# A change to a kernel

A Trainium2 kernel in raw Bass. Each change is traced through the code before it is run; then its result is given, and at the end why.

## The inputs

From the reference program:

~~~python
D_MODEL = 1024
BATCH = 1
SEQ = 512
DEPTH = 1
ATT_PATTERNS = ((128, 1), (512, 4), (2048, 16))
ATT_GROUPS = len(ATT_PATTERNS)
ATT_HEADS = 8
ATT_HEAD_DIM = 64
ATT_WIDTH = ATT_HEADS * ATT_HEAD_DIM
ATT_BLOCK = 128
RWKV_WIDTH = D_MODEL
RWKV_HEAD_DIM = 64
RWKV_HEADS = RWKV_WIDTH // RWKV_HEAD_DIM
DECAY_LORA = 64
AAA_LORA = 64
GATE_LORA = 160
D_FF = 2816
CONV_WIDTH = 3
N_BRANCHES = 2
ATT_IN = ATT_GROUPS * 3 * ATT_WIDTH
RWKV_IN = 3 * RWKV_WIDTH + DECAY_LORA + AAA_LORA + GATE_LORA
GATE_IN = N_BRANCHES * D_MODEL
N_IN = ATT_IN + RWKV_IN + GATE_IN
RMS_EPS = 1e-6
GN_EPS = 64e-5
CHUNK = 64
Q_BLOCK = 128
MLA_HEADS = 8
MLA_NOPE = 64
MLA_ROPE = 32
MLA_QK = MLA_NOPE + MLA_ROPE
MLA_V = 64
Q_LORA = 256
KV_LORA = 128
ROPE_BASE = 10000.0
CA_HEADS = 8
CA_HEAD_DIM = 64
LEFT_CHUNKS = 8
BAND = (LEFT_CHUNKS + 1) * CHUNK
MAX_REL = 256
MLA_WIDTH = MLA_HEADS * MLA_V
CA_WIDTH = CA_HEADS * CA_HEAD_DIM
N_GROUPS = 4
EXPERTS_PER_GROUP = 8
TOP_K = 2
EXPERT_FF = 256
def setup_inputs(seed=0):
    out = dict(first_inputs(seed))
    for name, value in second_inputs(seed + 1).items():
        if name != "x":
            out[name + "_2"] = value
    return out
def setup_inputs(seed=0):
    import zlib
    import numpy as np
    out = dict(_drawn_inputs(seed))
    spreads = {}
    factors = {'norm1_w': 2.967,
     'b_gate': 4.536,
     'w2': 7.34,
     'a0': 4.233,
     'k_k': 4.53,
     'k_a': 3.9,
     'lnx_w': 4.505,
     'lnx_b': 7.19,
     'conv_b': 3.769,
     'g_mix_2': 4.79,
     'g_q_2': 8.0,
     'g_kv_2': 8.0,
     'b_rg_2': 18.691,
     'b_re_2': 17.972,
     'g_final_2': 7.793,
     'g_ffn_2': 5.404}
    for name, (base, spread) in spreads.items():
        noise = np.random.default_rng([zlib.crc32(name.encode()), seed]).standard_normal(out[name].shape)
        drawn = base * np.exp(spread * noise) if base else spread * noise
        out[name] = __import__('jax').numpy.asarray(drawn.astype(out[name].dtype))
    for name, factor in factors.items():
        out[name] = (out[name] * factor).astype(out[name].dtype)
    return out
~~~

## The kernel

This version passes the check below. Parts that the changes do not touch are left out, as marked.

~~~python
from contextlib import ExitStack
import numpy as np
import concourse.bass as bass
from concourse import mybir
F32 = mybir.dt.float32
F32R = mybir.dt.float32r
I32 = mybir.dt.int32
ACT = mybir.ActivationFunctionType
ALU = mybir.AluOpType
AX = mybir.AxisListType
P = 128
T = 512
D = 1024
KT = D // P
R = 4
SLOT = 2048
# ... lines 17 to 23 left out
SLOTS = 64
# ... lines 25 to 94 left out
def job_made(quad, name, part):
    return quad * NJOBS + JOB_AT[name, part] + 1
def job_bank(name, part):
    return 4 + 2 * (JOB_AT[name, part] % 2)
def job_emptied(quad, i):
    engine = JOBS[i][2]
    return engine, quad * PER_QUAD[engine] + sum(who == engine for _, _, who in JOBS[:i + 1])
class Link:
    def __init__(self, eng, sem):
        self.eng, self.sem, self.n, self.off = eng, sem, 0, 0
# ... lines 105 to 110 left out
def build(nc, a, stop=99):
    with ExitStack() as ctx:
# ... lines 113 to 116 left out
        def sem(name):
            return ctx.enter_context(nc.semaphore(name))
# ... lines 119 to 124 left out
        arena = sb("arena", [P, 37888])
        ps = ctx.enter_context(nc.psum_tensor("ps", [P, 8, 512], F32))
        def area(at, *dims):
            n = int(np.prod(dims))
            v = arena[:, at:at + n]
            if len(dims) == 1:
                return v
            if len(dims) == 2:
                return v.rearrange("p (a b) -> p a b", b=dims[1])
            return v.rearrange("p (a b c) -> p a b c", b=dims[1], c=dims[2])
# ... lines 135 to 208 left out
        H3_PIECES = [(hT[:, k, :], H3_HIGH[:, k, :], H_LOW[:, k, :]) for k in range(KT)]
        OB_PIECES = [(OB[:, k, :], OB_HIGH[:, k, :], OB_LOW[:, k, :]) for k in range(4)]
        M2_PIECES = [(merged2[:, k, :], M2_HIGH[:, k, :], M2_LOW[:, k, :]) for k in range(KT)]
        PIECE_AT = {"OA": 0, "H3": 4, "OB": 12, "M2": 16}
        def out_weight(i):
            m = FIRST["mla_out"] + 4 + i
            size = SLOT // 2 if i < 4 or (i < 12 and i % 2 == 1) else SLOT
            high = OUT_W_HIGH[i % 2 + (2 if i >= 4 else 0)]
            return m, high[:, 0:size], ring[:, m % R, 0:size], W_LOW[:, m % R, 0:size]
        H4_HIGH, H4_LOW = [rounded("h4_" + n, offset_of["arena"] + at * 4, KT, T) for n, at in (("high", 6656), ("low", 10752))]
        IN2_W_HIGH = [rounded(f"in2_w_high_{i}", offset_of["arena"] + at * 4, SLOT)[:, :] for i, at in enumerate((14848, 28672))]
        def in2_weight(i):
            m = FIRST["in2"] + i
            size = SLOT // 2 if i == 2 else SLOT
            return m, IN2_W_HIGH[i % 2][:, 0:size], ring[:, m % R, 0:size], W_LOW[:, m % R, 0:size]
        H2T = area(4096, 4, D)
        H2_HIGH = rounded("h2_high", offset_of["hT"], 4, D)
        H2_LOW = rounded("h2_low", offset_of["arena"] + 4096 * 4, 4, D)
        PICKS = rounded("picks", offset_of["arena"] + 10240 * 4, 2, 4, 2 * SLOTS)
        XE = area(8192, 2, 8, 2 * SLOTS)
        SG, MH, MHT = area(11264, 256), area(11520, 256), area(11776, 2, 2 * SLOTS)
        YO = area(12288, 2, D)
        WR, BRT = area(12288, KT, 36), area(12576, 36)
        RL, LOGITS = area(12672, 4, 36), area(8192, T)
        rt_ = [area(12832 + 160 * i, 160) for i in range(12)]
        C2S = small[:, 88:96]
        mod2 = small[:, 96:144]
        rt_e = area(14880, 20)
        MCON = area(14912, 224)
        BEF, SLOT_NO, ROWS = MCON[:, 0:128], MCON[:, 128:192], MCON[:, 192:224]
        SEL, F1, F2 = [area(15136 + 128 * i_, 4, 32) for i_ in range(3)]
        RK, RM = area(15520, 4, 32), area(15648, 4, 34)
        NRD, SINK = area(15844, 4), area(15848, 12)
        IDX = area(15796, 8).bitcast(mybir.dt.uint32)
        WGT, ROW0, RANK2, RANK_IN, WGT_IN = [area(15804 + 8 * i_, 8) for i_ in range(5)]
        GY, GX = area(16384, 8, D), area(24576, 4, D)
        EXPERT_W = [ring[:, (FIRST["moe"] + i) % R, :] for i in range(R)] + [area(28672 + i * SLOT, SLOT) for i in range(2)]
        SECOND_W = [area(at + i * SLOT, SLOT) for at, count in ((16384, 4), (32768, 2)) for i in range(count)]
        EPSC, GNC, ZERO, ONE, ZSINK = [small[:, i:i + 1] for i in range(5)]
        NM, DEN = [small[:, at:at + 4].rearrange("p (a b) -> p a b", b=2) for at in (6, 10)]
        RD = small[:, 14:16]
        PK = small[:, 144:160].rearrange("p (a b c) -> p a b c", b=2, c=4)
        OMU, OKA, GAIN = small[:, 20:47], small[:, 48:56], small[:, 56:64]
        PLS = [small[:, 64:72], small[:, 72:80]]
        ZERO8 = small[:, 80:88]
        RSTD = sb("rstd", [P, T])[:, :]
        full = [sem(f"full{i}") for i in range(R)]
        half_done = sem("half_done")
        freed = {"A": sem("freed_by_act"), "D": sem("freed_by_dve")}
        act_link, dve_link, pool_link = sem("act_link"), sem("dve_link"), sem("pool_link")
        got_const, got_x, got_lora, got_g2, got_masks, got_x1 = [sem(n) for n in (
            "got_const", "got_x", "got_lora", "got_g2", "got_masks", "got_x1")]
        squared, summed, rooted, normed = sem("squared"), sem("summed"), sem("rooted"), sem("normed")
        first_full = [sem(f"first_block_loaded_{i}") for i in range(8 - FIRST_ON_PE)]
        first_summed, first_columned, first_scaled = sem("first_summed"), sem("first_columns_made"), sem("first_scaled")
        consts_made, columned = sem("consts_made"), sem("columns_made")
        ada_full, ada_used = [sem("ada_even_loaded"), sem("ada_odd_loaded")], sem("ada_used")
        scaled = sem("scaled")
        logged = sem("logarithm_made")
        lora_ready = sem("lora_ready")
        made = sem("made")
        emptA, emptD = sem("emptied_by_act"), sem("emptied_by_dve")
        chan, cum, decay, maskp = sem("chan_ready"), sem("cum_ready"), sem("decay_ready"), sem("masked_by_pool")
        stepped, state_ready = sem("stepped"), sem("state_ready")
        y_made, mean_made, var_made, g_made = sem("y_made"), sem("mean_made"), sem("var_made"), sem("g_made")
        y_added, centred, y_sq, y_root, y_final = [sem(n) for n in (
            "y_added", "centred", "y_squared", "y_rooted", "y_final")]
        wo_high, wo_low, merged_high, merged_low = [sem(n) for n in (
            "w_o_high_made", "w_o_low_made", "merged_high_made", "merged_low_made")]
        out_w_high, out_w_low, piece_high, piece_low = [sem(n) for n in (
            "out_weights_high", "out_weights_low", "piece_high_made", "piece_low_made")]
        in2_w_high, in2_w_low, h4_high = [sem(n) for n in ("in2_weights_high", "in2_weights_low", "h4_high_made")]
        gate_ready, lat_gate = sem("gate_ready"), sem("latent_gate_ready")
        scored, masked, peaked, probbed, turned, turnedS, weighed, outed, diag_made = [sem(n) for n in (
            "scored", "masked", "peaked", "probbed", "turned", "turned_copied", "weighed", "outed", "diagonal_made")]
        squares_added = sem("squares_added")
        ADDED_AT = {1: 0, 2: KT - 1, 4: 2 * (KT - 1)}
        norm_scaled, norm_applied = sem("norm_scaled"), sem("norm_applied")
        SCALED_AT, APPLIED_AT = {1: 0, 3: 8, 4: 16}, {1: 0, 2: 8, 3: 16, 4: 24}
        h_high, w_high, w_low = [sem(n) for n in ("h_high_made", "weights_high_made", "weights_low_made")]
        h1_high, h1_low, w_split, w1_high = [sem(n) for n in ("h1_high_made", "h1_low_made", "weights_split", "weights_cast")]
        convd, silud, hidd = sem("conv_scaled"), sem("silu_ready"), sem("hidden_ready")
        silu_c, got_bias, got_pos, got_router = sem("silu_c"), sem("got_bias"), sem("got_positions"), sem("got_router")
        bias_row, bias_out = sem("bias_row"), sem("bias_out")
        lat_sq, lat_sum, lat_root, lat_ready = [sem("latent_" + n) for n in ("squared", "summed", "rooted", "ready")]
        angled, rotated, band_ready = sem("angled"), sem("sines"), sem("band_ready")
        h2_high, h2_low = sem("h2_high_made"), sem("h2_low_made")
        logits_copied, logits_turned = sem("logits_copied"), sem("logits_turned")
        routed, route_exp, h2_made, h2_ready, selected, ranked, counted, rounds_ready, indexed = [sem(n) for n in (
            "logits_made", "route_exp", "h2_made", "h2_ready", "selected", "ranked", "counted", "rounds_ready", "indexed")]
        gu_done, down_made, placed, gathered, xe_ready, silu_m, mhid = [sem(n) for n in (
            "gate_up_done", "down_made", "placed", "gathered", "tokens_ready", "moe_silu", "moe_hidden")]
        expert_full = [sem("expert_" + n) for n in ("gate_even", "gate_odd", "up_even", "up_odd", "down_even", "down_odd")]
        second_full = [sem("second_" + n) for n in ("gate_even", "gate_odd", "up_even", "up_odd", "down_even", "down_odd")]
        hid_turned, hid_ready = sem("moe_hidden_turned"), sem("moe_hidden_ready")
# ... lines 304 to 309 stand in the diff
        out_scaled = sem("out_scaled")
        stored = sem("stored")
        HALVES = {"lora": (0, 3), "rkv": (0, 24), "rw_out": (8, 8), "qk": (12, 12), "v": (6, 6),
                  "at_gate": (8, 0), "at_out": (0, 8), "w_o": (0, 8), "up": (0, 44), "down": (0, 8),
                  "in2": (9, 8), "lat2": (14, 14), "mla_out": (8, 8), "band_out": (8, 8),
                  "w_out2": (0, 8), "moe": (0, 8)}
        BEFORE, na, nd = {}, 0, 0
        for ph, _k in PHASES:
            BEFORE[ph] = {"A": na, "D": nd}
            x_, y_ = HALVES.get(ph, (0, 0))
            na, nd = na + x_, nd + y_
        def full_value(m):
            up0, up1 = FIRST["up"], FIRST["up"] + 22
            ups = sum(1 for x in range(up0, min(m, up1 - 1) + 1) if x % R == m % R)
            return 16 * (m // R + 1 + ups)
        def drain_psum(pe, phase):
            for e in "AD":
                if BEFORE[phase][e]:
                    pe.wait_ge(freed[e], BEFORE[phase][e])
        def bc(v, n):
            return v.unsqueeze(2).broadcast_to([v.shape[0], v.shape[1], n])
        def rep(v, n):
            return v.unsqueeze(1).broadcast_to([v.shape[0], n, v.shape[1]])
        def chunks(v):
            return v.rearrange("p (c k) -> p c k", k=C)
        def chunks2(v):
            return v.rearrange("p s (c k) -> p s c k", k=C)
        def rep2(v):
            return v.unsqueeze(1).unsqueeze(1).broadcast_to([P, 2, 4, C])
# ... lines 339 to 343 left out
        def parts1(pair, i):
            qt, hp = pair
# ... lines 346 to 361 left out
        def parts_mla(pair, i):
            qt, hp = pair
# ... lines 364 to 368 left out
        def parts_band(pair, i):
            qt, hp = pair
# ... lines 371 to 382 left out
        def _(sp):
            for src, dst in ((a["consts"][:, 0:CONST_AT["near"][0]], const[:]), (a["cols"], cols[:])):
                sp.dma_start(dst, src).then_inc(got_const, 16)
            xv = a["x"].rearrange("(k p) t -> p k t", p=P)
            n = [0]
            def load(src, parts=P):
                m = n[0]
                n[0] += 1
                if m >= R:
                    sp.wait_ge(half_done, 2 * (m - R) + 2)
                size = src.shape[1] * src.shape[2]
                dst = ring[0:parts, m % R, 0:size].rearrange("p (k c) -> p k c", c=src.shape[2])
                sp.dma_start(dst, src).then_inc(full[m % R], 16)
            def wcols(w, c0, nc_=256):
                return w.rearrange("(k p) c -> p k c", p=P)[:, :, c0:c0 + nc_]
            def load_summed(i):
                sp.dma_start(FIRST_W[i], wcols(a["w_ada"], (FIRST_ON_PE + i) * 256)).then_inc(first_full[i], 16)
# ... lines 400 to 402 left out
            sp.dma_start(x_in, xv).then_inc(got_x, 16)
            for i in range(FIRST_ON_PE, len(FIRST_W)):
                load_summed(i)
            sp.dma_start(W2A2[0:64, :], a["w2"]).then_inc(got_lora, 16)
            sp.dma_start(W2A2[64:128, :], a["a2"]).then_inc(got_lora, 16)
            def load_ada(step):
                for i in ADA_STEPS[step]:
                    if i >= 2:
                        sp.wait_ge(ada_used, i - 1)
                    name, j = ("w_ada", 8 + i // 2) if i < 32 else ("w_ada_2", (i - 32) // 2)
                    rows = a[name].rearrange("(k p) c -> p k c", p=P)[:, i % 2 * 4:i % 2 * 4 + 4]
                    sp.dma_start(ADA_TILE[i % 2], rows[:, :, j * 256:j * 256 + 256]).then_inc(ada_full[i % 2], 16)
# ... lines 415 to 426 left out
            sp.wait_ge(made, 4 * NJOBS)
            sp.wait_ge(emptD, 4 * PER_QUAD["D"])
            sp.wait_ge(emptA, 4 * PER_QUAD["A"])
            sp.dma_start(G2[:, 0, :], a["g2"][0:128, :]).then_inc(got_g2, 16)
            sp.dma_start(G2[0:32, 1, :], a["g2"][128:160, :]).then_inc(got_g2, 16)
# ... lines 432 to 439 left out
            for i, c0 in enumerate(AFTER):
                load_ada(20 + i)
                load(wcols(a["w_in"], c0))
                if i == 3:
                    sp.wait_ge(half_done, 2 * FIRST["qk"])
                    sp.dma_start(masks, a["consts"][:, CONST_AT["near"][0]:CONST_AT["near"][0] + 1792]).then_inc(got_masks, 16)
# ... lines 446 to 449 left out
            for g in range(4):
                load(wcols(a["w_o"], g * 256))
                if g == 0:
                    sp.wait_ge(scored, SCORED[len(pairs)])
                    sp.dma_start(xT, xv).then_inc(got_x1, 16)
            upv = a["w_up"].rearrange("(k p) (g c) -> p g k c", p=P, g=2)
            first = n[0]
            def up_load(m, j):
                for g in range(2):
                    dst = ring[:, m % R, :].rearrange("p (g k c) -> p g k c", g=2, c=P)[:, g]
                    sp.dma_start(dst, upv[:, g, :, j]).then_inc(full[m % R], 8 * 2)
            with sp.Fori(0, 5) as i:
                for j in range(R):
                    m = first + j
                    sp.wait_ge(half_done, i * (2 * R) + (2 * (m - R) + 2))
                    up_load(m, bass.ds(i * (R * P) + j * P, P))
            for j in range(20, 22):
                m = first + j
                sp.wait_ge(half_done, 2 * (m - R) + 2)
                up_load(m, bass.ds(j * P, P))
# ... lines 470 to 485 left out
            for c in range(2):
                load(wcols(a["w_uv_2"], c * 256))
            for g in range(4):
                load(wcols(a["w_in_2"], 1952 + g * 256))
            for g in range(4):
                load(wcols(a["w_oa_2"], g * 256))
            for g in range(4):
                load(wcols(a["w_in_2"], 1952 + D + g * 256))
                load(wcols(a["w_ob_2"], g * 256))
            for g in range(4):
                load(wcols(a["w_out_2"], g * 256))
            if stop < 6:
                return
            gv = a["w_gate_2"].rearrange("e (p k) f -> p e k f", p=P)
            uv = a["w_up_2"].rearrange("e (p k) f -> p e k f", p=P)
            wd = a["w_down_2"].rearrange("e (k p) d -> p e k d", p=P)
            PARTS = ((0, gv, 256), (1, uv, 256), (2, wd, D))
            def expert_load(dst, w, c_, expert, signal):
                sp.dma_start(dst.rearrange("p (k c) -> p k c", c=c_),
                             w[:, expert].rearrange("p e k c -> p (e k) c")).then_inc(signal, 16)
            for part, w, c_ in PARTS:
                for e in range(2):
                    sp.wait_ge(half_done, 2 * (n[0] - R) + 2 * min(2 * part + e, R - 1) + 2)
                    expert_load(EXPERT_W[2 * part + e], w, c_, bass.ds(e, 1), expert_full[2 * part + e])
            for part, w, c_ in PARTS:
                for e in range(2):
                    expert_load(SECOND_W[2 * part + e], w, c_, bass.ds(2 + e, 1), second_full[2 * part + e])
            for part, w, c_ in PARTS:
                sp.wait_ge(*((gu_done, 3), (gu_done, 4), (down_made, 2))[part])
# ... lines 515 to 533 stand in the diff
                sp.dma_start(outv[:, k:k + 2], hT[:, k:k + 2]).then_inc(stored, 16)
            sp.wait_ge(stored, 16 * 4)
        @block.tensor
        def _(pe):
            n = [0]
            def slot():
                m = n[0]
                n[0] += 1
                pe.wait_ge(full[m % R], full_value(m))
                return m
            def half(m, hf, bank, rhs, width=P, kts=KT, out=None, start=True, stop=True, inc=1, cols_=256, slot_=None):
                w = ring[:, m % R, 0:kts * cols_].rearrange("p (k c) -> p k c", c=cols_)
                dst = ps[0:width, bank, :] if out is None else out
                for k in range(kts):
                    mm = pe.matmul(dst, w[:, k, hf * P:hf * P + width], rhs(k),
                                   start=(start and k == 0), stop=(stop and k == kts - 1))
                mm.then_inc(half_done, inc)
            def wait_bank(phase, hh, who):
                cnt = who(hh)
                if cnt:
                    pe.wait_ge(freed[cnt[0]], cnt[1])
            pe.wait_ge(got_const, 32)
            def norm_sum(k_norm, first=0, last=KT):
                for k in range(first, last):
                    pe.wait_ge(squared, KT * k_norm + k + 1)
                    mm = pe.matmul(ps[:, 6, :], ones, hT[:, k, :], start=(k == 0), stop=(k == KT - 1))
                if last == KT:
                    mm.then_inc(summed, 1)
            def norm_total(k_norm):
# ... lines 563 to 1110 left out
            rounds = pe.value_load(NRD[0:1, 0:1].bitcast(I32), min_val=1, max_val=T // SLOTS)
# ... lines 1112 to 1123 left out
            def expert_pair(pair, j, weights, full_, loaded):
                pe.wait_ge(xe_ready, pair * 2 + 2)
                for part in range(2):
                    for k in range(KT):
                        for e in range(2):
                            if k == 0:
                                pe.wait_ge(full_[2 * part + e], loaded)
                            w = weights[2 * part + e].rearrange("p (k c) -> p k c", c=256)
                            mm = pe.matmul(ps[e * SLOTS:(e + 1) * SLOTS, 2 + part, 0:256],
                                           XE[:, j, k, e * SLOTS:(e + 1) * SLOTS], w[:, k, :],
                                           start=(k == 0), stop=(k == KT - 1))
                    mm.then_inc(gu_done, 1)
                gather(pair * 2 + 4, 1 - j, 0)
                gather(pair * 2 + 4, 1 - j, 1)
                pe.wait_ge(mhid, pair + 1)
                for f in range(2):
                    mm = pe.transpose(ps[:, 6, f * P:f * P + P], MH[:, f * P:f * P + P], ident)
                mm.then_inc(hid_turned, 1)
                pe.wait_ge(hid_ready, pair + 1)
                pe.wait_ge(copied["A"], pair + 1)
                pe.wait_ge(copied["D"], pair + 1)
                for e in range(2):
                    pe.wait_ge(full_[4 + e], loaded)
                for c in range(2):
                    for f in range(2):
                        for e in range(2):
                            w = weights[4 + e].rearrange("p (k c) -> p k c", c=D)
                            mm = pe.matmul(ps[e * SLOTS:(e + 1) * SLOTS, 4 + c, :], MHT[:, f, e * SLOTS:(e + 1) * SLOTS],
                                           w[:, f, c * 512:c * 512 + 512], start=(f == 0), stop=(f == 1))
                mm.then_inc(down_made, 1)
# ... lines 1154 to 1163 stand in the diff
                        mm.then_inc(mix_turned, 1)
            pe.wait_ge(freed["D"], BEFORE["moe"]["D"] + 1)
            norm_sum(5)
        @block.scalar
        def _(act):
            lg = Link(act, logged)
            act.wait_ge(got_const, 32)
            def norm_square(k, ready, value):
                act.wait_ge(ready, value)
                act.activation(hT[:, k, :], xT[:, k, :], ACT.Square).then_inc(squared, 1)
            def norm_apply(k_norm, gains, shifts):
                for k in range(KT):
                    act.wait_ge(norm_scaled, SCALED_AT[k_norm] + k + 1)
                    act.activation(hT[:, k, :], hT[:, k, :], ACT.Identity, scale=gains[:, k:k + 1],
                                   bias=shifts[:, k:k + 1]).then_inc(norm_applied, 1)
            def norm_root(k_norm):
                act.preload_act_table_set("natural_log_exp_and_others")
                act.wait_ge(summed, k_norm + 1)
                lg.done(act.activation(RSTD, ps[:, 6, :], ACT.Ln, scale=1.0 / D, bias=EPSC))
                act.activation(RSTD, RSTD, ACT.Exp, scale=-0.5, bias=ZERO).then_inc(rooted, 1)
            act.wait_ge(consts_made, 1)
            act.wait_ge(got_x, 16)
            for k in range(KT):
                act.activation(hT[:, k, :], x_in[:, k, :], ACT.Square).then_inc(squared, 1)
            norm_root(0)
            for k in range(KT):
                act.wait_ge(first_scaled, k + 1)
                act.activation(hT[:, k, :], hT[:, k, :], ACT.Identity, bias=mod[:, k:k + 1]).then_inc(normed, 1)
            if stop < 1:
                return
            act.wait_ge(got_lora, 32)
            for i, (dst, rows) in enumerate(((LOW, P), (GLO, P), (GLO2, 32))):
                act.wait_ge(half_done, 2 * FIRST["lora"] + (1, 2, 4)[i])
                act.activation(dst[0:rows], ps[0:rows, i, :], ACT.Identity,
                               scale=OMU[0:rows, 24 + i:25 + i], bias=ZERO[0:rows]).then_inc(scaled, 1)
# ... lines 1199 to 1204 left out
            act.activation(ZSINK, ZERO, ACT.Copy).then_inc(lora_ready, 1)
# ... lines 1206 to 1214 left out
            for q in range(4):
# ... lines 1216 to 1225 left out
                def scale_own(i):
# ... lines 1227 to 1229 left out
                    act.activation(tmp[hf][part], ps[:, (q * 6 + i) % 4, :], ACT.Identity,
                                   scale=OMU[:, o:o + 1], bias=ZERO).then_inc(scaled, 1)
# ... lines 1232 to 1241 left out
                for s in range(2):
                    act.wait_ge(emptD, job_emptied(q, JOB_AT["ssq", s])[1])
                    lg.done(act.activation(tmp[s][10], tmp[s][10], ACT.Ln, bias=ZERO))
                    act.activation(tmp[s][10], tmp[s][10], ACT.Exp, scale=-0.5, bias=ZERO).then_inc(decay, 1)
# ... lines 1246 to 1266 left out
            def y_roots(j):
# ... lines 1268 to 1272 left out
                act.activation(rs, rs, ACT.Exp, scale=-0.5, bias=ZERO).then_inc(y_root, 1)
# ... lines 1274 to 1331 left out
            def out_weight_high(i):
                if i >= 16:
                    return
                m, high, full_, _ = out_weight(i)
# ... lines 1336 to 1338 left out
                act.activation(high, full_, ACT.Copy).then_inc(out_w_high, 1)
# ... lines 1340 to 1432 left out
            def up_col(tap, g, jj, cb):
                base = (COL_AT["conv_w"] + tap * 44 if tap < 3 else COL_AT["conv_b"]) + g * FT
                i = cb(jj)
                return cols[:, base + i:base + i + 1] if isinstance(i, int) else cols[:, bass.ds(i + base, 1)]
# ... lines 1437 to 1462 left out
            def in2_weight_high(i):
                if i >= 9:
                    return
                m, high, full_, _ = in2_weight(i)
# ... lines 1467 to 1469 left out
                act.activation(high, full_, ACT.Copy).then_inc(in2_w_high, 1)
# ... lines 1471 to 1483 left out
            act.activation(ANG[:, 0:2, :], ANG[:, 0:2, :], ACT.Sin, bias=ZERO).then_inc(rotated, 1)
# ... lines 1485 to 1504 left out
            act.activation(LRT, LRT, ACT.Exp, scale=-0.5, bias=ZERO).then_inc(lat_root, 2)
# ... lines 1506 to 1516 left out
            for g in range(4):
                for i in range(2 * g, 2 * g + 2):
                    act.activation(LAT_GATE[i], LAT_GATE[i], ACT.Sigmoid, bias=ZERO).then_inc(lat_gate, 1)
# ... lines 1520 to 1525 left out
            for g in range(4):
                for hf in range(2):
# ... lines 1528 to 1533 left out
                    act.activation(gate2[:, i % 2, :], ps[:, i % 2, :], ACT.Sigmoid, bias=ZERO).then_inc(freed["A"], 1)
# ... lines 1535 to 1556 left out
            for hf in range(2):
                for tt in range(4):
                    act.activation(H2_HIGH[:, tt, hf * 512:hf * 512 + 512], H2T[:, tt, hf * 512:hf * 512 + 512],
                                   ACT.Copy).then_inc(h2_high, 1)
            act.activation(SINK[:, 0:1], ZERO, ACT.Copy).then_inc(copied["A"], 1)
            for b in range(2):
                act.activation(SINK[:, 2 + b:3 + b], ZERO, ACT.Copy).then_inc(y_stored[b], 16)
            act.wait_ge(rounds_ready, 1)
            rounds = act.value_load(NRD[0:1, 0:1].bitcast(I32), min_val=1, max_val=T // SLOTS)
            ybuf = a["y_scratch"].rearrange("(e t) d -> t e d", t=2 * SLOTS)
            def tokens(value, par, hf):
                act.wait_ge(gathered, value)
                act.activation(XE[:, par, 4 * hf:4 * hf + 4].rearrange("p k s -> p (k s)"), ps[:, hf, :],
                               ACT.Copy).then_inc(xe_ready, 1)
            tokens(1, 0, 0)
            tokens(2, 0, 1)
            with act.Fori(0, rounds) as r:
                with act.Fori(0, 8) as i:
                    for j in range(2):
                        pair = r * 16 + i * 2 + j
                        act.wait_ge(gu_done, pair * 2 + 3)
                        act.activation(SG, ps[:, 2, 0:256], ACT.Silu).then_inc(silu_m, 1)
                        tokens(pair * 2 + 3, 1 - j, 0)
                        tokens(pair * 2 + 4, 1 - j, 1)
                        act.wait_ge(down_made, pair + 2)
                        act.wait_ge(y_stored[j], r * 128 + i * 16 + 16)
                        act.activation(YO[:, j, 0:512], ps[:, 4, :], ACT.Copy).then_inc(copied["A"], 1)
                        act.wait_ge(copied["A"], pair + 2)
                        act.wait_ge(copied["D"], pair + 2)
# ... lines 1586 to 1592 stand in the diff
        @block.gpsimd
        def _(pool):
            if stop < 1:
                return
            for q in range(4):
                for li, b in enumerate(LEVELS):
                    for g in range(2):
                        if li == 0:
                            pool.wait_ge(made, job_made(q, "akT", g))
                            pool.wait_ge(emptD, job_emptied(q, JOB_AT["abT", g])[1])
                        elif li == 1:
                            pool.wait_ge(made, job_made(q, "rkT", g))
                        else:
                            pool.wait_ge(made, job_made(q, f"y{LEVELS[li - 2]}", g))
                        pool.tensor_tensor(chunks2(work(6 if li % 2 == 0 else 8, g)), chunks2(work(5, g)),
                                           rep2(cst(f"level{b}")), ALU.mult).then_inc(maskp, 1)
            def weights_low(j, value):
                pool.wait_ge(w_high, value)
                slot_ = (FIRST["up"] + j) % R
                pool.tensor_tensor(W_LOW[:, slot_, :], ring[:, slot_, :], W_HIGH[:, j % 2, :].bitcast(F32), ALU.subtract).then_inc(w_low, 1)
            for j in range(2):
                weights_low(j, j + 1)
            with pool.Fori(0, 5) as i:
                for j in range(2, 2 + R):
                    weights_low(j, i * R + (j + 1))
            for d in range(12):
                slot_, size = (FIRST["down"] + d) % R, (2048, 2048, 1536)[d % 3]
                pool.wait_ge(w_high, 22 + d + 1)
                pool.tensor_tensor(W_LOW[:, slot_, 0:size], ring[:, slot_, 0:size], W_HIGH[:, d % 2, 0:size].bitcast(F32),
# ... lines 1622 to 1634 left out
            pool.dma_start(BT, bass.AP(a["bias_scratch"].tensor, 127, [[639, P], [P * 640, 8], [1, T]])).then_inc(got_bias, 16)
# ... lines 1636 to 1644 left out
            rounds = pool.value_load(NRD[0:1, 0:1].bitcast(I32), min_val=1, max_val=T // SLOTS)
            with pool.Fori(0, rounds) as r:
# ... lines 1647 to 1649 left out
                pool.tensor_tensor(SINK[:, 10:11], ZERO, ZERO, ALU.add).then_inc(round_held, 1)
                for tt in range(4):
                    for w in range(2):
                        pool.indirect_dma_start(GY[:, 2 * tt + w, :], None, a["y_scratch"],
                                                bass.IndirectOffsetOnAxis(ap=IDX[:, 2 * tt + w:2 * tt + w + 1], axis=0)).then_inc(fetched[tt], 16)
                pool.wait_ge(round_held, r + 1)
        @block.vector
        def _(dve):
            lk = Link(dve, dve_link)
            tt, ts, stt = dve.tensor_tensor, dve.tensor_scalar, dve.scalar_tensor_tensor
            lk(dve.memset(EPSC, EPS))
            lk(dve.memset(GNC, GN_EPS))
            dve.memset(ZERO, 0.0).then_inc(dve_link, 1)
# ... lines 1663 to 1665 left out
            lk.done(ts(OMU, col("mu", 0, 27), -1.0, 1.0, ALU.mult, ALU.add))
            ts(OKA, col("k_a", 0, 8), -1.0, 1.0, ALU.mult, ALU.add).then_inc(consts_made, 1)
            def add_rows(j, w, c, first):
                if first and j >= 5:
                    dve.wait_ge(columned, j - 4)
                for k in range(len(c)):
                    if first and k == 0:
                        ins = ts(ACC[:, j % 5, :], w[:, 0, :], c[0], None, ALU.mult)
# ... lines 1674 to 1686 left out
            def gain(m, which, w):
                lk.done(ts(GAIN, m[:, which * 24 + 8:which * 24 + 16], 1.0, None, ALU.add))
# ... lines 1689 to 1693 left out
            for i, w in enumerate(FIRST_W):
                dve.wait_ge(first_full[i], 16)
                lk.done(ts(FIRST_SUM[:, i, :], w[:, 0, :], col("c", 0), None, ALU.mult))
# ... lines 1697 to 1734 left out
            for q in range(4):
# ... lines 1736 to 1745 left out
                for s in range(2):
# ... lines 1747 to 1749 left out
                    lk.done(ts(t_[9], t_[1], col("k_k", 2 * q + s), None, ALU.mult))
                    tt(t_[10], t_[9], t_[9], ALU.mult).then_inc(chan, 1)
                for s in range(2):
                    made_wait(q, "ssq", s)
                    ts(tmp[s][10], ps[:, job_bank("ssq", s), :], 1e-24, None, ALU.max).then_inc(emptD, 1)
                    add_previous(2 + s)
                for s in range(2):
# ... lines 1757 to 1760 left out
                    lk.done(ts(t_[10], t_[4], col("k_a", j), OKA[:, j:j + 1], ALU.mult, ALU.add))
# ... lines 1762 to 1869 left out
            def out_weight_low(i):
                if i >= 16:
                    return
                _, high, full_, low = out_weight(i)
                dve.wait_ge(out_w_high, i + 1)
                tt(low, full_, high.bitcast(F32), ALU.subtract).then_inc(out_w_low, 1)
# ... lines 1876 to 1880 left out
            def attend(u0, parts_of, prob, OT, split_beside=False):
                def peaks(i):
# ... lines 1883 to 1896 left out
                    ts(NM[:, i % 2, :], peak, -pt["scale"], None, ALU.mult).then_inc(peaked, 1)
# ... lines 1898 to 1972 left out
            def up_slot(jj, cb, lbase):
# ... lines 1974 to 1985 left out
                high, low = ((HID_HIGH[:, i, :], HID_LOW[0][:, i, :]) if isinstance(i, int) else
                             [v.rearrange("p a t -> p (a t)") for v in (HID_HIGH[:, bass.ds(i, 1), :], HID_LOW[1][:, bass.ds(i - 2, 1), :])])
# ... lines 1988 to 1992 left out
            def up_col(tap, g, jj, cb):
                base = COL_AT["conv_w"] + tap * 44 + g * FT
                i = cb(jj)
                return cols[:, base + i:base + i + 1] if isinstance(i, int) else cols[:, bass.ds(i + base, 1)]
# ... lines 1997 to 2010 left out
            def in2_weight_low(i):
                _, high, full_, low = in2_weight(i)
                dve.wait_ge(in2_w_high, i + 1)
                tt(low, full_, high.bitcast(F32), ALU.subtract).then_inc(in2_w_low, 1)
# ... lines 2015 to 2031 left out
            lk.done(ts(ANG[:, 2, :], ANG[:, 2, :], cst("freq"), None, ALU.mult))
            for i_, quarter in enumerate((0.0, 0.25)):
                o_, tr = ANG[:, i_, :], ANG[:, 3, :]
                lk.done(ts(tr, ANG[:, 2, :], 1.0 / (2 * np.pi), quarter, ALU.mult, ALU.add))
                lk.done(ts(tr, tr, ROUND, -ROUND, ALU.add, ALU.add))
# ... lines 2037 to 2039 left out
                lk.done(ts(o_, o_, quarter * 2 * np.pi, PI_, ALU.add, ALU.min))
                ins = ts(o_, o_, -PI_, None, ALU.max)
# ... lines 2042 to 2046 left out
            lk.done(ts(SIN, ANG[:, 0, :], cst("rotsign"), None, ALU.mult))
# ... lines 2048 to 2087 left out
            ts(ONE, ZERO, 1.0, None, ALU.add).then_inc(band_ready, 1)
# ... lines 2089 to 2138 left out
            for tt_ in range(4):
                lk.done(tt(WIDE[:, tt_], LE[:, tt_].rearrange("p (g e) -> p g e", e=8), bc(OG[:, tt_], 8), ALU.mult))
            for tt_ in range(4):
                red(ES[:, tt_], WIDE[:, tt_].rearrange("p g e -> p e g"), ALU.add)
# ... lines 2143 to 2152 left out
            W1, W2 = rt_[9][:, 0:4], rt_[9][:, 4:8]
            lk.done(ts(W1, ex[:, :, 4], 1.0, None, ALU.add))
            lk.done(tt(W1, W1, GS, ALU.mult))
            lk.done(dve.reciprocal(W1, W1))
            lk.done(tt(W2, W1, ex[:, :, 4], ALU.mult))
            for tt_ in range(4):
                lk.done(dve.tensor_copy(WGT[:, 2 * tt_:2 * tt_ + 1], W1[:, tt_:tt_ + 1]))
                lk.done(dve.tensor_copy(WGT[:, 2 * tt_ + 1:2 * tt_ + 2], W2[:, tt_:tt_ + 1]))
            for F_, O_ in ((F1, O1), (F2, O2)):
                for tt_ in range(4):
                    lk.done(tt(F_[:, tt_].rearrange("p (g e) -> p g e", e=8), bc(OG[:, tt_], 8), rep(O_[:, tt_], 4), ALU.mult))
            tt(SEL, F1, F2, ALU.add).then_inc(selected, 1)
            def low_tokens(hf):
                for tt_ in range(4):
                    dve.wait_ge(h2_high, 4 * hf + tt_ + 1)
                    tt(H2_LOW[:, tt_, hf * 512:hf * 512 + 512], H2T[:, tt_, hf * 512:hf * 512 + 512],
                       H2_HIGH[:, tt_, hf * 512:hf * 512 + 512].bitcast(F32), ALU.subtract).then_inc(h2_low, 1)
            low_tokens(0)
            dve.wait_ge(ranked, 1)
            dve.wait_ge(counted, 1)
            lk.done(dve.tensor_copy(RK, ps[:, 6, 0:128].rearrange("p (t e) -> p t e", e=32)))
            lk.done(dve.tensor_reduce(NRD[:, 1:2], ps[:, 3, 0:32], AX.X, ALU.max))
            lk.done(ts(NRD[:, 1:2], NRD[:, 1:2], 1.0 / SLOTS, (SLOTS - 1.0) / SLOTS - 0.5 + 0.5 / SLOTS, ALU.mult, ALU.add))
            lk.done(ts(NRD[:, 1:2], NRD[:, 1:2], ROUND, -ROUND, ALU.add, ALU.add))
            dve.tensor_copy(NRD[:, 0:1].bitcast(I32), NRD[:, 1:2]).then_inc(rounds_ready, 1)
            far = 4096.0
            lk.done(stt(RM[:, :, 0:32], SEL, -far, RK, ALU.mult, ALU.add))
            lk.done(ts(RM[:, :, 0:32], RM[:, :, 0:32], far, None, ALU.add))
            lk.done(ts(RM[:, :, 32:34], RM[:, :, 0:2], -float(SLOTS), None, ALU.add))
# ... lines 2182 to 2187 stand in the diff
                   rank_.broadcast_to([P, 4, SLOTS]), ALU.is_equal).then_inc(placed, 1)
            place(0, 0, 0)
            place(1, 0, 1)
            low_tokens(1)
            two = lambda ap: ap.rearrange("p (t w) -> p t w", w=2)
            for w, F_ in enumerate((F1, F2)):
                lk.done(tt(SEL, F_, RK, ALU.mult))
                red(two(RANK2)[:, :, w], SEL, ALU.add)
                lk.done(tt(F_, F_, rep(ROWS, 4), ALU.mult))
                red(two(ROW0)[:, :, w], F_, ALU.add)
            lk.done(dve.memset(GX, 0.0))
            dve.wait_ge(rounds_ready, 1)
            rounds = dve.value_load(NRD[0:1, 0:1].bitcast(I32), min_val=1, max_val=T // SLOTS)
            def mix_second(r, tt_):
                dve.wait_ge(half_mixed, r * 4 + (tt_ + 1))
# ... lines 2203 to 2216 stand in the diff
                        for second in range(2):
                            place(i * 4 + (2 * j + 2 + second), 1 - j, second)
                        dve.wait_ge(gu_done, pair * 2 + 4)
                        dve.wait_ge(silu_m, pair + 1)
                        tt(MH, ps[:, 3, 0:256], SG, ALU.mult).then_inc(mhid, 1)
                        dve.wait_ge(hid_turned, pair + 1)
                        dve.tensor_copy(MHT.rearrange("p f s -> p (f s)"), ps[:, 6, 0:256]).then_inc(hid_ready, 1)
                        dve.wait_ge(down_made, pair + 2)
                        dve.wait_ge(y_stored[j], r * 128 + i * 16 + 16)
                        dve.tensor_copy(YO[:, j, 512:D], ps[:, 5, :]).then_inc(copied["D"], 1)
                dve.wait_ge(placed, r * 32 + 34)
                ts(RM, RM, -float(SLOTS), None, ALU.add).then_inc(round_link, 1)
                dve.wait_ge(round_link, r * 5 + 5)
                for tt_ in range(4):
                    dve.wait_ge(fetched[tt_], r * 32 + 32)
                    stt(GX[:, tt_, :], GY[:, 2 * tt_, :], WGT_IN[:, 2 * tt_:2 * tt_ + 1], GX[:, tt_, :],
                        ALU.mult, ALU.add).then_inc(half_mixed, 1)
                    if tt_ >= 1:
                        mix_second(r, tt_ - 1)
                mix_second(r, 3)
            for k in range(KT):
                dve.wait_ge(mix_turned, k + 1)
                stt(xT[:, k, :], ps[:, MIX_BANK[k], :], mod2[:, 40 + k:41 + k], xT[:, k, :], ALU.mult, ALU.add).then_inc(freed["D"], 1)
            dve.wait_ge(rooted, 6)
            for k in range(KT):
                stt(hT[:, k, :], xT[:, k, :], col("g_final_2", k), RSTD, ALU.mult, ALU.mult).then_inc(out_scaled, 1)
def kernel(**inputs):
    import numpy as _np
    import concourse.bacc as _bacc
# ... lines 2246 to 2289 left out
~~~

## The check

Each version is built for the chip and then run in the instruction-level simulator with its race detector on. The run must end, and the outputs must be finite and agree with the reference within bounds. A version can fail by a data race, a semaphore race, a deadlock, NaN or inf, wrong values, a read of memory that it has not written, or a refusal by the build. The simulator fills memory that was never written with NaN and refuses most reads of bytes that still belong to an earlier tile.

## Change 1, to the kernel above

~~~diff
--- before.py
+++ after.py
@@ -304,6 +304,7 @@
         copied = {"A": sem("result_by_act"), "D": sem("result_by_dve")}
         y_stored = [sem("results_stored_even"), sem("results_stored_odd")]
         fetched = [sem(f"fetched{i}") for i in range(4)]
+        step_begun = sem("step_begun")
         mixed = [sem(f"mixed_{i}") for i in range(4)]
         MIX_BANK = (6, 0, 1, 2, 3, 4, 5, 7)
         mix_turned, round_link, half_mixed, round_held = [sem(n) for n in ("mix_turned", "round_link", "half_mixed", "round_held")]
@@ -515,19 +516,21 @@
                 for e in range(2):
                     expert_load(EXPERT_W[2 * part + e], w, c_, bass.ds(4 + e, 1), expert_full[2 * part + e])
             for part, w, c_ in PARTS:
-                sp.wait_ge(*((gu_done, 7), (gu_done, 8), (down_made, 4))[part])
+                sp.wait_ge(*((gu_done, 5), (gu_done, 6), (down_made, 3))[part])
                 for e in range(2):
-                    expert_load(EXPERT_W[2 * part + e], w, c_, bass.ds(6 + e, 1), expert_full[2 * part + e])
+                    expert_load(SECOND_W[2 * part + e], w, c_, bass.ds(6 + e, 1), second_full[2 * part + e])
             sp.wait_ge(rounds_ready, 1)
             rounds = sp.value_load(NRD[0:1, 0:1].bitcast(I32), min_val=1, max_val=T // SLOTS)
             with sp.Fori(2, rounds * 8) as q:
                 quad = sp.snap(q % 8, min_val=0, max_val=7)
-                for j in range(2):
+                for j, buffers, full_ in ((0, EXPERT_W, expert_full), (1, SECOND_W, second_full)):
                     pair = q * 2 + j
+                    if j:
+                        sp.wait_ge(step_begun, q + 1)
                     for part, w, c_ in PARTS:
-                        sp.wait_ge(*((gu_done, pair * 2 + 1), (gu_done, pair * 2 + 2), (down_made, pair + 1))[part])
+                        sp.wait_ge(*((gu_done, pair * 2 - 1), (gu_done, pair * 2), (down_made, pair))[part])
                         for e in range(2):
-                            expert_load(EXPERT_W[2 * part + e], w, c_, bass.ds(quad * 4 + (2 * j + e), 1), expert_full[2 * part + e])
+                            expert_load(buffers[2 * part + e], w, c_, bass.ds(quad * 4 + (2 * j + e), 1), full_[2 * part + e])
             outv = a["out"].rearrange("(k p) t -> p k t", p=P)
             for k in range(0, KT, 2):
                 sp.wait_ge(out_scaled, k + 2)
@@ -1154,10 +1157,10 @@
             expert_pair(0, 0, EXPERT_W, expert_full, 16)
             expert_pair(1, 1, SECOND_W, second_full, 16)
             with pe.Fori(1, rounds * 8) as q:
-                for j in range(2):
-                    expert_pair(q * 2 + j, j, EXPERT_W, expert_full, q * 32 + j * 16)
+                expert_pair(q * 2, 0, EXPERT_W, expert_full, q * 16 + 16)
+                expert_pair(q * 2 + 1, 1, SECOND_W, second_full, q * 16 + 16)
             for tt in range(4):
-                pe.wait_ge(mixed[tt], rounds)
+                pe.wait_ge(mixed[tt], rounds + 1)
                 for k in range(KT):
                     mm = pe.transpose(ps[:, MIX_BANK[k], tt * P:tt * P + P], GX[:, tt, k * P:k * P + P], ident)
                     if tt == 3:
@@ -1586,7 +1589,7 @@
                         act.dma_start(ybuf[:, bass.ds(i * 2 + j, 1), :].rearrange("t e d -> t (e d)"),
                                       YO[:, j, :]).then_inc(y_stored[j], 16)
                 for tt in range(4):
-                    act.wait_ge(mixed[tt], r + 1)
+                    act.wait_ge(mixed[tt], r + 2)
             for k in range(KT):
                 norm_square(k, freed["D"], BEFORE["moe"]["D"] + k + 1)
             norm_root(5)
@@ -2182,6 +2185,8 @@
             ts(SINK[:, 4:5], ZERO, 1.0, None, ALU.add).then_inc(copied["D"], 1)
             ts(SINK[:, 6:7], ZERO, 1.0, None, ALU.add).then_inc(down_made, 1)
             ts(SINK[:, 8:9], ZERO, 1.0, None, ALU.add).then_inc(gu_done, 2)
+            for tt_ in range(4):
+                ts(SINK[:, (1, 3, 5, 7)[tt_]:(2, 4, 6, 8)[tt_]], ZERO, 1.0, None, ALU.add).then_inc(mixed[tt_], 1)
             def place(col_, par, second):
                 rank_ = RM[:, :, col_:col_ + 1] if isinstance(col_, int) else RM[:, :, bass.ds(col_, 1)]
                 tt(PICKS[:, par, :, second * SLOTS:(second + 1) * SLOTS], SLOT_NO.unsqueeze(1).broadcast_to([P, 4, SLOTS]),
@@ -2203,14 +2208,19 @@
                 stt(GX[:, tt_, :], GY[:, 2 * tt_ + 1, :], WGT_IN[:, 2 * tt_ + 1:2 * tt_ + 2], GX[:, tt_, :],
                     ALU.mult, ALU.add).then_inc(mixed[tt_], 1)
             with dve.Fori(0, rounds) as r:
+                dve.wait_ge(mixed[0], r + 1)
                 ts(RANK_IN, RANK2, 0.0, SLOTS - 1.0, ALU.max, ALU.min).then_inc(round_link, 1)
                 dve.wait_ge(round_link, r * 5 + 1)
                 tt(IDX, RANK_IN, ROW0, ALU.add).then_inc(indexed, 1)
+                dve.wait_ge(mixed[1], r + 1)
                 tt(WGT_IN, RANK_IN, RANK2, ALU.is_equal).then_inc(round_link, 1)
                 dve.wait_ge(round_link, r * 5 + 2)
+                dve.wait_ge(mixed[2], r + 1)
                 tt(WGT_IN, WGT_IN, WGT, ALU.mult).then_inc(round_link, 1)
+                dve.wait_ge(mixed[3], r + 1)
                 ts(RANK2, RANK2, -float(SLOTS), None, ALU.add).then_inc(round_link, 1)
                 with dve.Fori(0, 8) as i:
+                    ts(SINK[:, 9:10], ZERO, 1.0, None, ALU.add).then_inc(step_begun, 1)
                     for j in range(2):
                         pair = r * 16 + i * 2 + j
                         dve.wait_ge(down_made, pair + 1)
~~~

### Trace

**Step 1. Hunks in order.**
- Semaphores: `step_begun` is added.
- SP: pair 3 now goes to `SECOND_W`/`second_full`, with waits 5, 6, 3. In the loop, even pairs go to `EXPERT_W` and odd pairs to `SECOND_W`. Thresholds drop by 2, 2 and 1, and odd pairs also wait `step_begun >= q + 1`.
- PE: the loop alternates buffers with threshold `q * 16 + 16`. The final wait becomes `mixed[tt] >= rounds + 1`.
- ACT: the round-end wait becomes `mixed[tt] >= r + 2`.
- DVE setup: four `ts` writes to `SINK` columns 1, 3, 5, 7, each adding 1 to `mixed[tt_]`.
- DVE loop: waits `mixed[0..3] >= r + 1` at each round's start, and one `ts` to `SINK[:, 9:10]` per step that increments `step_begun`.

**Step 2. Do the buffers overlap anything?** `SECOND_W` holds four slots at 16384 to 24576 and two at 32768 to 36864. `GY = area(16384, 8, D)` is also 16384 to 24576, so the gate and up slots are exactly GY. `GX` is 24576 to 28672, and `EXPERT_W`'s last two slots are 28672 to 32768. The arena ends at 37888. Reusing `SECOND_W` every step therefore needs ordering against the fetches into GY and the mixes that read it.

**Step 3. Reuse thresholds.** `gu_done` starts at 2 from DVE, so after pair p it is 2p+3 (gate) and 2p+4 (up). `down_made` starts at 1 and becomes p+2.
- Pair 3 replaces pair 1: 5, 6, 3 match.
- In the loop, a pair replaces pair−2: 2(pair−2)+3 = 2·pair−1, then 2·pair, then pair. At q=2, j=0, pair 4: 7, 8, 4, which is pair 2 finished. At q=8, j=1, pair 17: 33, 34, 17, which is pair 15 finished. At q=15, j=1, pair 31: 61, 62, 31, pair 29.

The thresholds are right.

**Step 4. Arrival counts.** `expert_full` gets 16 for pair 0, 32 for pair 2, 48 for pair 4. `second_full` gets 16, 32, 48 for pairs 1, 3, 5. PE asks for `q * 16 + 16`: 32 at q=1, 48 at q=2, 144 at q=8. Each semaphore has one load in flight, because the next load waits for PE's use of the previous one. This respects the Trainium skill's DMA engine page, which asks for one semaphore per in-flight slot.

**Step 5. GY across a round boundary.** Can pair 17's load overwrite GY while round 0 is mixing? SP needs `step_begun >= 9`, produced by DVE at r=1, i=0. Before that, DVE passes `mixed[0..3] >= 2`: one from setup and one from round 0's `mix_second`. `mix_second` reads the odd GY rows and itself waits `half_mixed`, whose increments complete the even-row reads. All GY reads are finished, and DVE's `fetched[tt_] >= 32` wait puts the fetches before them. The other direction, fetches against PE's last `SECOND_W` reads, rests on Pool waits at lines 1647 to 1649, which are left out. No verdict is taken from them.

**Step 6. Can it hang?** Step 2's odd load needs `step_begun` 3, which DVE gives after pair 3, loaded before the loop. At q=8, pair 16 loads into `EXPERT_W` without `step_begun`. SP then stops until round 0's mix is done, and that mix needs only pairs up to 15. For r=0 the `mixed >= 1` waits are met by setup. The last round gives `mixed = rounds + 1`, which PE wants; ACT's r+2 at r=0 is 2. With one round, SP's q runs 2 to 7 and `step_begun` reaches 8. No cycle appears.

**Step 7. The new SINK writes.** `SINK` is `area(15848, 12)`, columns 15848 to 15859, clear of `NRD`, which ends at 15848. Its users must be listed by column.
- ACT: `SINK[:, 0:1]`, then `for b in range(2): act.activation(SINK[:, 2 + b:3 + b], ZERO, ACT.Copy).then_inc(y_stored[b], 16)`, which is columns 2 and 3.
- DVE before the change: 4, 6, 8.
- Pool: 10.
- DVE new: `(1, 3, 5, 7)[tt_]` gives columns 1, 3, 5, 7, and the loop uses 9.

Column 3 is written by ACT at b=1 and by DVE at tt_=1, on all 128 partitions. Columns 1, 5, 7 and 9 are new to both.

**Step 8. Is column 3 ordered by some wait?** Question one: does DVE reach its write after ACT's? ACT issues its write after all eight `h2_high` increments, and that write's own signal is `y_stored[1]`. Before its write, DVE has waited in `low_tokens(0)` for `h2_high >= 4`, plus `ranked` and `counted`. `low_tokens(1)`, which asks for 5 to 8, comes after `place`. Even 8 would only cover ACT's H2_HIGH copies, not the later SINK write. DVE first waits on `y_stored[1]` inside its step loop, and `copied["A"]` does not cover it either: that increment is ACT's column 0 write, ahead of columns 2 and 3.

Question two: does ACT write after DVE? ACT's `act.wait_ge(rounds_ready, 1)` stands after its SINK writes, and `rounds_ready` itself precedes DVE's write. `mixed[1]`, the signal of DVE's write, is waited on by ACT only at the round's end. The neighbouring DVE signals `copied["D"]`, `down_made` and `gu_done` are consumed by ACT in its loop, again later. ACT's left-out lines 1535 to 1556 precede the H2_HIGH copies. A wait there on this DVE write would block the later `h2_high` increments, but the printed code shows none.

The Trainium skill's overview page calls the engines independent processors, with unsynchronised access to one memory a real hazard. The pair is therefore a write against a write, on the same bytes, from two engines with no order. The stored values are never used, but the accesses still conflict.

**Step 9. Remaining places.** `SINK[:, 9:10]` is rewritten by DVE each step. Between two writes DVE waits `hid_turned`, which follows `mhid`, signalled by a DVE instruction issued after the earlier write; the skill calls VectorE's queue strict FIFO. The `ts` operands are SBUF fp32, the same form as columns 4, 6 and 8, so they are legal. One more semaphore brings the printed list to roughly 156 of the 256 on the core, of which some are reserved. SP's `rounds` arithmetic is unchanged.

**Step 10. Weighing.** The double buffering, counts and GY hand-over hold in the printed lines. The fault is `SINK` column 3, claimed by ACT's `y_stored[1]` seed and by DVE's `mixed[1]` seed. It lies before the expert loop, on every run, and does not depend on the round count. The forecast is that the race detector reports two unordered writes there.

Verdict before the run: it fails with a data race (chance of passing: 6 in 100).

### Result

The version failed with a data race.

~~~text
RaceCondition: Single-core race (core 0)
WRITE(arena) without proper synchronization with prior op WRITE(arena) which is Activation instruction #852, but this WRITE is only synchronized with Activation instructions through #845.
Prior Instruction I-14744 : ACT Activation out=[dt.float32@arena_set+15851:[[37888, 128], [1, 1]]] in=[dt.float32@small_set+2:[[160, 128], [1, 1]], 0, 1, 0] func=ActivationFunctionType.Copy  update:S[results_stored_odd]+=16
Current Instruction I-18688 : DVE TensorScalarPtr out=[dt.float32@arena_set+15851:[[37888, 128], [1, 1]]] in=[dt.float32@small_set+2:[[160, 128], [1, 1]], 1] op0=AluOpType.add reverse0=False op1=AluOpType.bypass reverse1=False apply_transpose=False is_tensor_scalar_addr=False is_scalar_tensor_tensor=False is_tensor_tensor_scan=False negate_second_output=False  update:S[mixed_1]++1
~~~

## Trying a fix

Steps 7 and 8 found this fault: column 15851 is 15848 + 3, `SINK` column 3. Prior write I-14744 (#852) is ACT's `results_stored_odd` seed; current write I-18688 is DVE's `mixed_1` seed, synchronized with ACT only through #845. The seed needs a column ACT never writes.

~~~diff
--- before.py
+++ after.py
@@ -2187,5 +2187,5 @@
             ts(SINK[:, 8:9], ZERO, 1.0, None, ALU.add).then_inc(gu_done, 2)
             for tt_ in range(4):
-                ts(SINK[:, (1, 3, 5, 7)[tt_]:(2, 4, 6, 8)[tt_]], ZERO, 1.0, None, ALU.add).then_inc(mixed[tt_], 1)
+                ts(SINK[:, (1, 9, 5, 7)[tt_]:(2, 10, 6, 8)[tt_]], ZERO, 1.0, None, ALU.add).then_inc(mixed[tt_], 1)
             def place(col_, par, second):
                 rank_ = RM[:, :, col_:col_ + 1] if isinstance(col_, int) else RM[:, :, bass.ds(col_, 1)]
~~~

Column 9 has no printed user but DVE's own `step_begun` write. DVE waits for `mixed[1] >= 1` before that write, so the reuse is ordered, and every seed and count stays. The remaining risks are a left-out user of columns 5, 7 or 9 and a later hazard in the GY hand-over, where Pool's lines 1647 to 1649 are unseen. The printed counts hold, so a pass is likely. Chance of passing: 87 in 100.

The patched version passed the check.

The pass confirms that moving the `mixed[1]` seed to column 9 removes the conflict, and that no other hazard showed in the simulator; the patched version was not run on a chip. It cures the fault by separating the bytes, adds no wait and gives up nothing of the change. A column is not the only remedy: a wait on `y_stored[1]` before the seed would order the writes. `SINK` column 11, with no printed user, was another place.

## Why change 1 failed

The rule comes from the message: two engines' writes to the same bytes must be ordered by a semaphore, even where both are dummy writes. Before the change ACT's seed stood unharmed because DVE used columns 4, 6 and 8.

ACT stores 0 and DVE stores 1, and no printed line reads `SINK`, so either order would leave a chip's results alone (not run): only the checker objects.

The trace in hindsight. The forecast was right. Steps 7 and 8 decided it, and the `h2_high >= 4` of step 8 agrees with the message's limit: if the instruction numbers are consecutive, #845 is the fourth of ACT's eight `h2_high` copies. Recounted: pair 17 waits 33, 34, 17; the threshold at q = 8 is 144; `step_begun >= 9` falls in round 1.

Step 5's reverse direction rested on left-out Pool lines, and step 9's "roughly 156" needs `FIRST_ON_PE`, which is not printed. Step 8 flagged left-out ACT lines, and the result settles that no wait there orders the pair. The patched version settles, for the simulator and the round count of its inputs, which is not printed, the absence of a hang; step 5's forward hand-over, pair 17's load after round 0's mix, is exercised only if that count is above one. The reverse one, the fetches after PE's last `SECOND_W` reads, occurs with one round too, so the passing run covers it in the simulator.

To carry over. When a change adds dummy writes only to raise a semaphore, list every engine's column of the shared scratch, with loop-computed slices expanded, and give each write its own bytes or an ordering wait, also between two writes of one engine such as DVE's to column 9.
